# A change to a kernel

A Trainium2 kernel in raw Bass for eight cores. Each change is traced through the code before it is run; then its result is given, and at the end why.

## The inputs

From the reference program:

~~~python
D_MODEL = 1024
BATCH = 1
SEQ = 1024
DEPTH = 1
MIX_WIDTH = D_MODEL
GLA_WIDTH = MIX_WIDTH // 2
GLA_HEADS = 4
GLA_DV = GLA_WIDTH // GLA_HEADS
GLA_DK = GLA_DV // 2
GLA_GATE_RANK = 16
GLA_GATE_NORMALIZER = 16.0
GLA_CHUNK = 64
SB_WIDTH = MIX_WIDTH - GLA_WIDTH
SB_HEAD_DIM = 64
SB_HEADS = SB_WIDTH // SB_HEAD_DIM
SB_BLOCK = 128
MEM_LEN = 256
MEM_HEADS = 4
MEM_HEAD_DIM = D_MODEL // MEM_HEADS
D_FF = -(-8 * D_MODEL // (3 * 256)) * 256
RMS_EPS = 1e-6
GLA_QK_W = GLA_HEADS * GLA_DK
GLA_V_W = GLA_HEADS * GLA_DV
IN_SIZES = (GLA_QK_W, GLA_QK_W, GLA_V_W, GLA_V_W, GLA_GATE_RANK, SB_WIDTH, SB_WIDTH, SB_WIDTH)
D_IN = sum(IN_SIZES)
kernel_name = "hybrid_gla_stickbreaking_memxattn_swiglu"
_drawn_inputs = setup_inputs
def setup_inputs(seed: int = 0) -> dict:
    key = jax.random.key(seed)
    ks = jax.random.split(key, 24)
    f32 = jnp.float32
    def w(k, shape, fan_in):
        return jax.random.normal(k, (DEPTH,) + shape, f32) * (fan_in ** -0.5)
    def gain(k, n):
        return 1.0 + 0.01 * jax.random.normal(k, (DEPTH, n), f32)
    return {
        "x": jax.random.normal(ks[0], (BATCH, SEQ, D_MODEL), f32),
        "mem": jax.random.normal(ks[1], (BATCH, MEM_LEN, D_MODEL), f32),
        "mix_norm_w": gain(ks[2], D_MODEL),
        "w_in": w(ks[3], (D_MODEL, D_IN), D_MODEL),
        "w_gk_up": w(ks[4], (GLA_GATE_RANK, GLA_QK_W), GLA_GATE_RANK),
        "b_gk": 0.1 * jax.random.normal(ks[5], (DEPTH, GLA_QK_W), f32),
        "gla_norm_w": gain(ks[6], GLA_DV),
        "sb_norm_w": gain(ks[7], SB_HEAD_DIM),
        "w_out": w(ks[8], (MIX_WIDTH, D_MODEL), MIX_WIDTH),
        "xattn_norm_w": gain(ks[9], D_MODEL),
        "mem_norm_w": gain(ks[10], D_MODEL),
        "w_mq": w(ks[11], (D_MODEL, D_MODEL), D_MODEL),
        "w_mkv": w(ks[12], (D_MODEL, 2 * D_MODEL), D_MODEL),
        "mq_norm_w": gain(ks[13], MEM_HEAD_DIM),
        "mk_norm_w": gain(ks[14], MEM_HEAD_DIM),
        "w_mo": w(ks[15], (D_MODEL, D_MODEL), D_MODEL),
        "ffn_norm_w": gain(ks[16], D_MODEL),
        "w_gate_up": w(ks[17], (D_MODEL, 2 * D_FF), D_MODEL),
        "w_down": w(ks[18], (D_FF, D_MODEL), D_FF),
    }
def setup_inputs(seed=0):
    import zlib
    import numpy as np
    out = dict(_drawn_inputs(seed))
    spreads = {}
    factors = {'mix_norm_w': 4.708,
     'b_gk': 3.433,
     'gla_norm_w': 8.0,
     'sb_norm_w': 8.0,
     'xattn_norm_w': 8.0,
     'mem_norm_w': 8.0,
     'mq_norm_w': 8.0,
     'mk_norm_w': 8.0,
     'ffn_norm_w': 8.0}
    for name, (base, spread) in spreads.items():
        noise = np.random.default_rng([zlib.crc32(name.encode()), seed]).standard_normal(out[name].shape)
        drawn = base * np.exp(spread * noise) if base else spread * noise
        out[name] = __import__('jax').numpy.asarray(drawn.astype(out[name].dtype))
    for name, factor in factors.items():
        out[name] = (out[name] * factor).astype(out[name].dtype)
    return out
~~~

## The kernel

This version passes the check below. Parts that the changes do not touch are left out, as marked.

~~~python
from contextlib import ExitStack
import concourse.bass as bass
from concourse import mybir
ACT = mybir.ActivationFunctionType
ALU = mybir.AluOpType
AX = mybir.AxisListType
F32 = mybir.dt.float32
F32R = mybir.dt.float32r
BF16 = mybir.dt.bfloat16
CORES = 8
P = 128
SEQ = 1024
D = 1024
KT = D // P
TT = SEQ // P
HALF = 512
MEM = 256
DFF = 2816
# ... lines 19 to 26 left out
CHUNK = 256
NCH = DFF // CHUNK
# ... lines 29 to 33 left out
PANELS = [("vs", 4), ("gg", 4), ("qs", 4), ("qg", 2), ("vg", 4), ("ks", 4), ("mk0", 4), ("mk1", 4), ("mv0", 4),
          ("wo0", 4), ("wo1", 4), ("mq0", 4), ("mq1", 4), ("mv1", 4), ("mo0", 4), ("mo1", 4)]
for _c in range(NCH):
    PANELS.append((f"gu{_c}", 4))
    if _c >= 2:
        PANELS.append((f"dn{_c - 2}", 2))
PANELS += [(f"dn{NCH - 2}", 2), (f"dn{NCH - 1}", 2)]
def piece_table():
    first, n = {}, 0
    for name, count in PANELS:
        first[name] = n
        n += count
    return first, n
FIRST, PIECES = piece_table()
COUNT = dict(PANELS)
def piece_of(name, j):
    if name in ("gu0", "gu1"):
        return FIRST["gu0"] + j // 2 * 4 + (name == "gu1") * 2 + j % 2
    return FIRST[name] + j
# ... lines 53 to 56 left out
    for after, more in extensions:
# ... lines 58 to 61 left out
        before, s = min(f for f in free if f[1] not in only or p in only[f[1]])
# ... lines 63 to 72 left out
RAW_SLOT = slots(9, [(a, r) for a, r, _ in EXT], {13: WO0, 14: WO0, 19: MO, 20: MO})
HI_SLOT = slots(8, [(a, h) for a, _, h in EXT], {10: WO, 11: WO})
# ... lines 75 to 81 left out
HI_ON, LO_ON = split_engines()
HI_COUNT = [HI_ON[:p + 1].count(HI_ON[p]) for p in range(PIECES)]
LO_COUNT = [LO_ON[:p + 1].count(LO_ON[p]) for p in range(PIECES)]
OUT_PARTS = [(0, 0, HALF), (1, HALF, HALF + CHUNK), (1, HALF + CHUNK, 2 * HALF)]
GROUPS = [(f"kg{_t}", (7, 6, 0, 1, 2, 3, 4, 5)[_t]) for _t in range(TT)]
GROUPS += [("vs0", 7), ("vs1", 6), ("vs2", 0), ("lrT0", 4), ("lrT1", 5), ("rT", 2),
           ("gate00", 1), ("gate01", 4), ("gate10", 5), ("gate11", 7), ("vs3", 6), ("gg", 2), ("vs4", 0), ("vs5", 7),
           ("kT0", 0), ("kT1", 1), ("kT2", 3), ("kT3", 4), ("qs", 5), ("vs6", 6), ("qg", 2), ("vs7", 7),
           ("qsT", 5), ("qgT", 2), ("vg", 0), ("y0", 4), ("y1", 5), ("y2", 7), ("y3", 6)]
for _g in range(8):
    GROUPS.append((f"ks{_g}", (2, 3, 0, 4, 2, 3, 0, 1)[_g]))
    if _g == 2:
        GROUPS.append(("S", 1))
    if _g == 4:
        GROUPS += [("ga0", 5), ("ga1", 6)]
    if _g == 5:
        GROUPS += [("go0", 7), ("go1", 4)]
GROUPS += [(f"z{u}", (2, 0)[u % 2]) for u in range(UNITS)] + [(f"aT{u}", 3 + u % 2) for u in range(UNITS)]
GROUPS += [("o0", 1), ("o1", 5), ("osum0", 2)]
GROUPS += [(f"mem{g}", 6 + g % 2) for g in range(6)]
GROUPS += [("mixT0", 0), ("osum1", 0), ("wo0", 2), ("wo1", 3), ("x2T0", 0), ("kh0", 6), ("kh1", 7), ("kh2", 4), ("kh3", 5),
           ("x2T1", 1), ("mq0", 2), ("mq1", 3), ("qT0", 6), ("mem6", 4), ("qT1", 7), ("sc0", 0), ("sc1", 1), ("mem7", 5),
           ("pT0", 2), ("pT1", 3), ("ov0", 6), ("ov1", 7), ("mo0", 2), ("mo1", 3), ("x3T0", 0), ("x3T1", 1)]
GROUPS += [(f"gu{c}", 4 + c % 3) for c in range(NCH)] + [(f"hT{c}", c % 2) for c in range(NCH)] + [("dn0", 2), ("dn1", 3)]
def bank_table():
    table, had = {}, [0] * 8
    for name, bank in GROUPS:
        table[name] = (bank, had[bank])
        had[bank] += 1
    return table
BANK = bank_table()
def last_uses():
    ends = {"vs": f"vs{TT - 1}", "vg": "S", "ks": "ks7", "mk0": "mem1", "mk1": "mem3", "mv0": "mem5", "mv1": "mem7"}
    group, count, n = {}, {}, 0
    order = sorted((piece_of(name, j), name, j) for name, pieces in PANELS for j in range(pieces))
    order.sort(key=lambda piece: released(piece[0]))
    for p, name, j in order:
        if j == COUNT[name] - 1 and name[:2] != "dn":
            group[p] = ends.get(name, name)
        else:
            n += 1
            count[p] = n
    return group, count
USED_GROUP, USED_COUNT = last_uses()
class Steps:
    def __init__(self, eng, sem):
        self.eng, self.sem, self.done = eng, sem, 0
    def mark(self, ins):
        ins.then_inc(self.sem, 1)
        self.done += 1
        return self.done
    def settle(self, upto=None):
        self.eng.wait_ge(self.sem, upto or self.done)
def build(nc, io):
    with ExitStack() as ctx:
# ... lines 137 to 139 left out
        def sem(name):
            return ctx.enter_context(nc.semaphore(name))
        raw = [at(f"raw{s}", kb, [P, 1024]) for s, kb in enumerate(RAW_AT)]
        wlo = [at(f"wlo{s}", kb, [P, 1024], F32R) for s, kb in enumerate(RAW_AT)]
        whi = [at(f"whi{s}", kb, [P, 1024], F32R) for s, kb in enumerate(HI_AT)]
# ... lines 145 to 175 left out
        V = 172
# ... lines 177 to 181 left out
        xres = at("xres", V, [P, D])
# ... lines 183 to 199 left out
        hT = {"b": [at(f"hTb_{n}", X + 36 + 4 * i, [P, KT, P], F32R) for i, n in enumerate(("hi", "lo"))],
              "a": [at(f"hTa_{n}", X + 44 + 4 * i, [P, KT, P], F32R) for i, n in enumerate(("hi", "lo"))]}
        hT32 = {"b": at("hTb_32", X + 40, [P, KT, P])}
        att = [at(f"att{i}", X + 2 * i, [P, HALF]) for i in range(4)]
        brk = [at(f"brk{i}", X + 8 + 2 * i, [P, HALF]) for i in range(2)]
# ... lines 205 to 209 left out
        sgate = [at(f"sgate{i}", XN + 12 + i, [P, CHUNK]) for i in range(2)]
        hid = [at(f"hid{i}", XN + 14 + i, [P, CHUNK]) for i in range(2)]
        hidhi = [at(f"hidhi{i}", 188 + i, [P, 2, P], F32R) for i in range(2)]
        hidlo = [at(f"hidlo{i}", 190 + i, [P, 2, P], F32R) for i in range(2)]
# ... lines 214 to 230 left out
        ps_all = ctx.enter_context(nc.psum_tensor("ps_all", [P, 8, HALF], F32))
        def bank(name):
            return ps_all[:, BANK[name][0], :]
        bank_full = [sem(f"bank_full{b}") for b in range(8)]
        bank_free = [sem(f"bank_free{b}") for b in range(8)]
        raw_landed = [sem(f"raw_landed{s}") for s in range(len(RAW_AT))]
        hi_made = {e: sem(f"hi_made_{e}") for e in ("act", "dve")}
        lo_made = {e: sem(f"lo_made_{e}") for e in ("dve",)}
        w_used = sem("w_used")
        wcols_landed, wgu_landed, mem_landed = sem("wcols_landed"), sem("wgu_landed"), sem("mem_landed")
        xres_landed, out_landed = sem("xres_landed"), sem("out_landed")
        kgw_landed = [sem(f"kgw_landed{k}") for k in range(KT)]
        x_landed = [sem(f"x_landed{k}") for k in range(KT + 1)]
        xn_landed = [sem(f"xn_landed{s}") for s in range(4)]
        xn_squared, xn_used = sem("xn_squared"), sem("xn_used")
        ones_ready = sem("ones_ready")
        consts_ready, kgw_hi, kgw_lo, x_hi, x_lo = (sem(n) for n in ("consts_ready", "kgw_hi", "kgw_lo", "x_hi", "x_lo"))
        row_written, rb_landed = sem("row_written"), sem("rb_landed")
        rstd_ready, rstd8_ready, log_ready, sums_ready = (sem(n) for n in ("rstd_ready", "rstd8_ready", "log_ready", "sums_ready"))
        lr3_ready, wgu_hi, wgu_lo, decay_ready, own_keys = (sem(n) for n in ("lr3_ready", "wgu_hi", "wgu_lo", "decay_ready", "own_keys"))
        kt_made = sem("kt_made")
        kt_hi, xt_hi, xt_lo, y_hi, y_lo = (sem(n) for n in ("kt_hi", "xt_hi", "xt_lo", "y_hi", "y_lo"))
        gx_ready, ge_ready, gm_ready, gr_ready = (sem(n) for n in ("gx_ready", "ge_ready", "gm_ready", "gr_ready"))
        mem_hi, mem_lo, kcomb_ready, kr_ready, kn_ready = (sem(n) for n in ("mem_hi", "mem_lo", "kcomb_ready", "kr_ready", "kn_ready"))
        sb_brk, sb_att, sb_av = sem("sb_brk"), sem("sb_att"), sem("sb_av")
        blocks_ready, o_sq, o_r, o_hi, o_lo = (sem(n) for n in ("blocks_ready", "o_sq", "o_r", "o_hi", "o_lo"))
        hT_hi, hT_lo = sem("hT_hi"), sem("hT_lo")
# ... lines 258 to 264 stand in the diff
            eng.wait_ge(bank_full[b], n + 1)
        def wait_evacuated(eng, name):
            b, n = BANK[name]
            eng.wait_ge(bank_free[b], n + 1)
        def wait_bank(eng, name):
            b, n = BANK[name]
            if n:
                eng.wait_ge(bank_free[b], n)
        def full(name):
            return bank_full[BANK[name][0]]
        def freed(name):
            return bank_free[BANK[name][0]]
        def w_hi_of(p):
            return whi[HI_SLOT[p][0]]
        def w_lo_of(p):
            return wlo[RAW_SLOT[p][0]]
        def landed(eng, p):
            s = RAW_SLOT[p][0]
            nth = sum(RAW_SLOT[q][0] == s for q in range(p + 1))
            eng.wait_ge(raw_landed[s], 16 * nth)
        def wait_used(eng, p):
            if p in USED_GROUP:
                wait_full(eng, USED_GROUP[p])
            else:
                eng.wait_ge(w_used, USED_COUNT[p])
# ... lines 290 to 294 left out
        def down_split_in(c):
            return {NCH - 2: [NCH - 3, NCH - 2], NCH - 1: [NCH - 1], NCH: []}.get(c, [c - 1])
# ... lines 297 to 299 left out
        def column_parts(k):
            return [slice(0, HALF), slice(HALF, SEQ)] if k == 0 else [slice(0, SEQ)]
        block = ctx.enter_context(nc.Block())
        @block.sync
        def _(sp):
# ... lines 305 to 322 left out
            for k in range(KT):
                for n, c in enumerate(column_parts(k)):
# ... lines 325 to 333 left out
            pieces(FIRST["gg"], 13)
# ... lines 335 to 348 left out
            sp.dma_start(xres[:], io["x_n"][0]).then_inc(xres_landed, 16)
            pieces(FIRST["mq0"] + len(early), PIECES)
            for i, (_, a, b) in enumerate(OUT_PARTS):
                sp.wait_ge(out_ready, i + 1)
                sp.dma_start(io["out"][:, a:b], xres[:, a:b]).then_inc(out_landed, 16)
            sp.wait_ge(out_landed, 16 * len(OUT_PARTS))
        @block.gpsimd
        def _(pool):
            st = Steps(pool, pool_step)
            pool.memset(ones[:], 1.0).then_inc(ones_ready, 1)
            for t, v in ((ident, 0.0), (gmask, 1.0), (negm, MASKED)):
                st.mark(pool.memset(t[:], v))
            st.settle()
# ... lines 362 to 364 left out
            st.mark(select(ident, ALU.not_equal, 1.0))
            st.mark(select(gmask, ALU.is_ge, 0.0))
            st.mark(select(negm, ALU.is_ge, 0.0))
            st.settle()
            st.mark(pool.tensor_copy(ident_b[:], ident[:]))
# ... lines 370 to 375 left out
        def _(pe):
            def three(dst, s_hi, s_lo, m_hi, m_lo, first, last):
                pe.matmul(dst, s_hi, m_hi, start=first, stop=False, skip_group_check=True)
                pe.matmul(dst, s_lo, m_hi, start=False, stop=False, skip_group_check=True)
                return pe.matmul(dst, s_hi, m_lo, start=False, stop=last, skip_group_check=True)
            def split_ready(p):
                pe.wait_ge(hi_made[HI_ON[p]], HI_COUNT[p])
                pe.wait_ge(lo_made[LO_ON[p]], LO_COUNT[p])
            def panel_k(name, k, per):
                p, w = piece_of(name, k // per), 1024 // per
                c = slice((k % per) * w, (k % per + 1) * w)
                return p, w_hi_of(p)[:, c], w_lo_of(p)[:, c]
            def token_group(name, group, dst, s_hi, s_lo, per=2, wait_k=None, last_use=True, ks_=range(KT)):
                for k in ks_:
# ... lines 390 to 392 left out
                    if k % per == 0:
                        split_ready(p)
                    if wait_k is not None:
                        wait_k(k)
                    ins = three(dst, s_hi(k), s_lo(k), m_hi, m_lo, k == 0, k == KT - 1)
                    if k == KT - 1:
                        ins.then_inc(full(group), 1)
                    elif last_use and k % per == per - 1:
                        ins.then_inc(w_used, 1)
            def transposes(group, srcs, wait=True):
                if wait:
                    wait_bank(pe, group)
                for j, src in enumerate(srcs):
                    n = src.shape[0]
                    ins = pe.transpose(bank(group)[0:src.shape[1], j * P:j * P + n], src, ident[0:n, 0:n])
                ins.then_inc(full(group), 1)
            pe.wait_ge(ones_ready, 1)
            for _ in range(WARM_UP):
                pe.matmul(bank("kg0")[:, 0:P], ones[:], ones[:], start=True, stop=True)
            def key_product(k, t, tokens, keys, first=False, last=False):
                ins = pe.matmul(bank(f"kg{t}")[:, 0:KG], tokens[:, k, t * P:(t + 1) * P], keys[:, k, :], start=first, stop=last,
                                skip_group_check=True)
                if last:
                    ins.then_inc(full(f"kg{t}"), 1)
            def key_products(k, tiles, part):
                pe.wait_ge(x_hi, part + 1)
                pe.wait_ge(kgw_hi, k + 1)
                for t in tiles:
                    key_product(k, t, xhi, kghi, first=k == 0)
# ... lines 422 to 436 left out
            for t in range(TT):
                key_product(k, t, xhi, kghi)
                key_product(k, t, xhi, kglo)
                key_product(k, t, xlo, kghi, last=True)
# ... lines 441 to 443 left out
            def value_products(t, ks_=range(KT)):
                tk = slice(t * P, (t + 1) * P)
                token_group("vs", f"vs{t}", bank(f"vs{t}"), lambda k: xhi[:, k, tk], lambda k: xlo[:, k, tk], last_use=t == TT - 1, ks_=ks_)
            def ranks_turned():
                pe.wait_ge(consts_ready, 1)
                pe.wait_ge(lr3_ready, 1)
                for hf in range(2):
# ... lines 451 to 453 left out
                    ins.then_inc(full(f"lrT{hf}"), 1)
            def norms_turned():
                pe.wait_ge(rstd_ready, 1)
                wait_bank(pe, "rT")
                pe.transpose(bank("rT")[0:TT, 0:P], rstd[:, 0:TT], ident[:]).then_inc(full("rT"), 1)
            def gates():
                pe.wait_ge(wgu_hi, 1)
                pe.wait_ge(wgu_lo, 1)
                for f in range(2):
                    for hf in range(2):
# ... lines 464 to 466 left out
                        pe.matmul(bank(g), wgu_split[:, f * P:(f + 1) * P], lrt[:, hf * HALF:(hf + 1) * HALF], start=True,
                                  stop=True).then_inc(full(g), 1)
# ... lines 469 to 480 left out
            own("gg", "gg")
# ... lines 482 to 489 left out
            transposes("qsT", [qtok[:, j * P:(j + 1) * P] for j in range(4)])
            wait_evacuated(pe, "qg")
            pe.wait_ge(own_keys, 1)
            transposes("qgT", [qtok[:, 512 + j * P:512 + (j + 1) * P] for j in range(2)] + [kgt[:, 0, j * P:(j + 1) * P] for j in range(2)])
            own("vg", "vg", last_use=False)
            def key_group(g, ks_=range(KT)):
                f, hf = g // 2, g % 2
                for k in ks_:
                    p, s_hi, s_lo = panel_k("ks", k, 2)
                    if k == 0:
                        wait_bank(pe, f"ks{g}")
                    if g == 0 and k % 2 == 0:
                        split_ready(p)
                    c, fc = slice(hf * HALF, (hf + 1) * HALF), slice(f * P, (f + 1) * P)
                    ins = three(bank(f"ks{g}"), s_hi[:, fc], s_lo[:, fc], xhi[:, k, c], xlo[:, k, c], k == 0, k == KT - 1)
                    if g == 7 and k % 2 and k < KT - 1:
                        ins.then_inc(w_used, 1)
                    if k == KT - 1:
                        ins.then_inc(full(f"ks{g}"), 1)
            for t in range(TT - 1):
                if t in (2, 4):
# ... lines 511 to 516 stand in the diff
                for k in range(KT):
                    y, kc = f"y{k // 2}", slice(k * P, (k + 1) * P)
                    if t == 0:
                        wait_bank(pe, y)
                    ins = three(bank(y)[:, (k % 2) * 256:(k % 2 + 1) * 256], xthi[t % 2][:, kc], xtlo[t % 2][:, kc], ktokhi[:, t, :],
                                ktoklo[:, t, :], t == 0 and k % 2 == 0, t == TT - 2)
                    if t == TT - 2 and k % 2:
# ... lines 524 to 530 stand in the diff
                    pe.wait_ge(y_hi, k // 2 + 1)
                    pe.wait_ge(y_lo, k // 2 + 1)
                p, m_hi, m_lo = panel_k("vg", k, 2)
                for pr in range(2):
                    c, fc = slice(pr * 256, (pr + 1) * 256), slice(pr * P, (pr + 1) * P)
                    ins = three(bank("S")[:, c], yhi[:, k, fc], ylo[:, k, fc], m_hi[:, c], m_lo[:, c], k == 0 and pr == 0, k == KT - 1)
                if k == KT - 1:
                    ins.then_inc(full("S"), 1)
                elif k % 2:
                    ins.then_inc(w_used, 1)
            def gla_scores(a, b):
                for n in range(a, b):
                    pr, sub = n // NSUB, n % NSUB
                    if n == 0:
                        pe.wait_ge(gm_ready, 1)
                        wait_bank(pe, "ga0")
                        wait_bank(pe, "ga1")
                    c = slice(pr * P + sub * SUB, pr * P + (sub + 1) * SUB)
                    for r in range(2):
                        rows = slice(64 * r, 64 * r + 64)
                        ins = pe.matmul(bank(f"ga{r}")[:, c], kx[rows, pr, sub, :], qx[rows, 0, pr, sub * SUB:(sub + 1) * SUB], start=True,
                                        stop=True)
                        if n == 2 * NSUB - 1:
                            ins.then_inc(full(f"ga{r}"), 1)
            def gla_outputs():
# ... lines 556 to 567 left out
                for pr in range(2):
                    for r in range(2):
                        rows = slice(64 * r, 64 * r + 64)
                        ins = pe.matmul(dst(r, pr), qx[rows, 1, pr, :], state[rows, pr, :], start=False, stop=True, skip_group_check=True)
                        if pr == 1:
                            ins.then_inc(full(f"go{r}"), 1)
            for g in range(3, 8):
                for k in range(KT):
                    key_group(g, [k])
# ... lines 577 to 580 left out
            def scores(d):
                pr, hf = d // 2, d % 2
                units, c = (2 * d, 2 * d + 1), slice(hf * HALF, (hf + 1) * HALF)
# ... lines 584 to 588 left out
                for r, u in enumerate(units):
                    rows = slice(SBD * r, SBD * r + SBD)
                    ins = pe.matmul(bank(f"z{u}"), qsT[rows, pr, :], ks[rows, pr, c], start=True, stop=hf == 1, skip_group_check=True)
                    if hf == 1:
                        ins.then_inc(full(f"z{u}"), 1)
                if hf == 0:
                    for u in units:
                        pe.matmul(bank(f"z{u}")[:, 0:P], ident_b[:], negm_b[:], start=False, stop=True,
                                  skip_group_check=True).then_inc(full(f"z{u}"), 1)
# ... lines 598 to 601 left out
            def values(d):
# ... lines 603 to 617 left out
                ins.then_inc(full(o) if d % 4 == 3 else sb_av, 1)
            def output_sums(n):
# ... lines 620 to 622 left out
                pe.matmul(bank(f"osum{n}")[:, 0:2 * P], ones[:], osq[:, 2 * P * n:2 * P * (n + 1)], start=True,
                          stop=True).then_inc(full(f"osum{n}"), 1)
            def memory_group(g, ks_=range(KT)):
                name = ("mk0", "mk1", "mv0", "mv1")[g // 2]
                tk = slice((g % 2) * P, (g % 2 + 1) * P)
# ... lines 628 to 677 left out
            transposes("x2T0", [xres[:, k * P:(k + 1) * P] for k in range(4)])
# ... lines 679 to 684 left out
            transposes("x2T1", [xres[:, k * P:(k + 1) * P] for k in range(4, 8)])
# ... lines 686 to 691 left out
            for n in range(2):
# ... lines 693 to 700 left out
                ins.then_inc(full(f"sc{n}"), 1)
            for n in range(2):
                memory_group(7, range(6 * n, 6 + 2 * n))
                pe.wait_ge(p_ready, n + 1)
                transposes(f"pT{n}", [prob[:, h, m * P:(m + 1) * P] for h in range(2 * n, 2 * n + 2) for m in range(2)])
            for n in range(2):
                for g in range(4 + 2 * n, 6 + 2 * n):
                    wait_evacuated(pe, f"mem{g}")
                wait_evacuated(pe, f"pT{n}")
                wait_bank(pe, f"ov{n}")
                for k in range(4 * n, 4 * n + 4):
                    for m in range(2):
                        ins = pe.matmul(bank(f"ov{n}")[:, (k % 4) * P:(k % 4 + 1) * P], vmem[:, m, k * P:(k + 1) * P],
                                        probt[:, 2 * (k // 2) + m, :], start=m == 0, stop=m == 1, skip_group_check=True)
                ins.then_inc(full(f"ov{n}"), 1)
            token_out("mo0", "ov", "a")
            token_out("mo1", "ov", "a", range(0, 4))
            wait_evacuated(pe, "mo0")
            transposes("x3T0", [xres[:, k * P:(k + 1) * P] for k in range(4)])
            token_out("mo1", "ov", "a", range(4, 8))
            def down(c):
                pe.wait_ge(f_hi, c + 1)
                wait_evacuated(pe, f"hT{c}")
                last = c == NCH - 1
                for f, n in [(f, n) for n in range(2) for f in range(2)] if last else [(f, n) for f in range(2) for n in range(2)]:
                    p = piece_of(f"dn{c}", f)
# ... lines 727 to 732 stand in the diff
                    if last and f == 1:
# ... lines 734 to 739 stand in the diff
            token_out("gu1", "x3", "b", range(0, 4))
            for c in range(NCH + 2):
                if c < NCH:
                    token_out(f"gu{c}", "x3", "b", range(4 if c < 2 else 0, KT))
                if 1 <= c <= NCH:
                    wait_evacuated(pe, f"gu{c - 1}")
                    transposes(f"hT{c - 1}", [hid[(c - 1) % 2][:, f * P:(f + 1) * P] for f in range(2)])
                if c >= 2:
                    down(c - 2)
        @block.scalar
        def _(act):
            st = Steps(act, act_step)
            def high(name, first=0, count=None):
                for j in range(first, COUNT[name] if count is None else first + count):
                    p = piece_of(name, j)
                    if HI_ON[p] == "act":
                        landed(act, p)
                        may_write_hi(act, p)
                        act.activation(w_hi_of(p)[:], raw[RAW_SLOT[p][0]][:], ACT.Identity).then_inc(hi_made["act"], 1)
            def squares(a, b):
                for t in range(a, b):
                    act.wait_ge(xn_landed[t % 4], 16 * (t // 4 + 1))
                    act.activation(xn[t % 4][:], xn[t % 4][:], ACT.Square, accum_out=ssq[:, t:t + 1]).then_inc(xn_squared, 1)
            def inverse_root(dst, ln, src, scale, ready):
                st.mark(act.activation(ln, src, ACT.Ln, bias=EPS, scale=scale))
                st.settle()
# ... lines 766 to 768 left out
            for k in range(KT):
                for n, c in enumerate(column_parts(k)):
                    act.wait_ge(x_landed[k + KT * n], 16)
                    act.activation(xhi[:, k, c], xraw[:, k, c], ACT.Identity, scale=wcols[:, WC_MIX + k:WC_MIX + k + 1]).then_inc(x_hi, 1)
                    if n == 0:
                        act.wait_ge(kgw_landed[k], 16)
                        act.activation(kghi[:, k, :], kgraw[:, k, :], ACT.Identity).then_inc(kgw_hi, 1)
            act.wait_ge(wgu_landed, 16)
            act.activation(wgu_split[:], wgu[:], ACT.Identity).then_inc(wgu_hi, 1)
            high("vs")
            for t in range(1, TT, 2):
                wait_full(act, f"kg{t}")
                act.activation(lr[:, t, :], bank(f"kg{t}")[:, 256:KG], ACT.Copy)
                act.activation(kgt[:, t, :], bank(f"kg{t}")[:, 0:256], ACT.Copy).then_inc(freed(f"kg{t}"), 1)
            squares(0, TT)
            act.wait_ge(xn_squared, TT)
            inverse_root(rstd[:, 0:TT], lnv[:, 0:TT], ssq[:, 0:TT], 1.0 / D, rstd_ready)
            def value_tile(t):
                wait_full(act, f"vs{t}")
                act.activation(vs[:, t, :], bank(f"vs{t}"), ACT.Identity, scale=rstd[:, t:t + 1]).then_inc(freed(f"vs{t}"), 1)
            act.wait_ge(rstd_ready, 1)
            value_tile(0)
            value_tile(1)
            high("gg", 0, 2)
# ... lines 793 to 798 stand in the diff
                    wait_full(act, g)
                    act.activation(pre[:, f, hf * HALF:(hf + 1) * HALF], bank(g), ACT.Identity,
                                   bias=wcols[:, WC_BGK + f:WC_BGK + f + 1]).then_inc(freed(g), 1)
            wait_full(act, "rT")
# ... lines 803 to 815 stand in the diff
            act.dma_start(rb[:], rstd_row.rearrange("t p -> (t p)").unsqueeze(0).to_broadcast([P, SEQ])).then_inc(rb_landed, 16)
            value_tile(2)
            value_tile(3)
            high("qs", 0, 2)
            act.wait_ge(sums_ready, 1)
            act.activation(gt[:, :, 0:PRIOR], gt[:, :, 0:PRIOR], ACT.Exp, scale=1.0 / 16).then_inc(decay_ready, 1)
            value_tile(4)
            high("qs", 2)
            value_tile(5)
            for t in range(TT - 1):
                act.wait_ge(kt_made, t + 1)
                act.activation(ktokhi[:, t, :], kgt[:, t + 1, :], ACT.Identity).then_inc(kt_hi, 1)
            wait_full(act, "gg")
            act.activation(gout[:], bank("gg"), ACT.Silu, scale=rstd[:, 0:1]).then_inc(freed("gg"), 1)
            act.preload_act_table_set("natural_log_exp_and_others")
            high("qg")
            wait_full(act, "qs")
            act.wait_ge(rstd8_ready, 1)
            act.activation(qtok[:, 0:512], bank("qs"), ACT.Identity, scale=rstd8).then_inc(freed("qs"), 1)
            value_tile(6)
            wait_full(act, "qg")
# ... lines 837 to 843 left out
            high("vg")
# ... lines 845 to 849 left out
            high("ks")
# ... lines 851 to 860 left out
            high("mk0")
            for h in range(GH):
                wait_full(act, f"go{h % 2}")
                n = st.mark(act.activation(gsq[:, h, :], bank(f"go{h % 2}")[:, h // 2 * GDV:(h // 2 + 1) * GDV], ACT.Square,
                                           accum_out=gss[:, h:h + 1]))
            st.settle(n)
# ... lines 867 to 870 left out
            def memory_out(g):
                wait_full(act, f"mem{g}")
                dst = (kraw if g < 4 else vmem)[:, g % 2, (g // 2 % 2) * HALF:(g // 2 % 2 + 1) * HALF]
# ... lines 874 to 894 left out
            def key_squares(n):
                for g in (n, n + 2):
                    wait_evacuated(act, f"mem{g}")
                for h in range(4):
                    i = 4 * n + h
                    done = st.mark(act.activation(ksq[:, i, :], kraw[:, n, h * 256:(h + 1) * 256], ACT.Square, accum_out=kss[:, i:i + 1]))
# ... lines 901 to 906 left out
            def turned_high(which, n):
                buf, g, c = "a" if which in ("mix", "ov") else "b", turned_group(which, n), slice(4 * n, 4 * n + 4)
# ... lines 909 to 919 left out
            def outputs_root(n):
                c, g = slice(2 * P * n, 2 * P * (n + 1)), f"osum{n}"
# ... lines 922 to 930 left out
            for d in range(UNITS // 2):
# ... lines 932 to 938 left out
                if d < 2:
                    high("mk1", 2 * d, 2)
                if d == 2:
                    high("mv0", 2, 2)
                if d in (3, 4):
                    high("wo0", 2 * d - 6, 2)
                if d in (5, 6):
                    high("wo1", d - 5, 1)
# ... lines 947 to 952 left out
            st.settle(krs_due)
            inverse_root(krs, kln, kss, 1.0 / 256, kr_ready)
            outputs_root(0)
            high("wo1", 2, 1)
# ... lines 957 to 960 left out
            high("wo1", 3, 1)
# ... lines 962 to 968 left out
            high("mq0")
            def sum_of_squares(n, sums, squared):
                act.activation(osq[:], xres[:, n * HALF:(n + 1) * HALF], ACT.Square,
# ... lines 972 to 975 left out
            high("mq1", 0, 2)
# ... lines 977 to 980 left out
            high("mq1", 2)
            act.wait_ge(x2_ss, 1)
            inverse_root(r2, x2ln, x2s[:, 2:3], 1.0 / D, r2_ready)
            high("mv1")
# ... lines 985 to 999 left out
            high("mo0")
# ... lines 1001 to 1013 left out
            high("mo1", 0, 1)
            turned_high("ov", 0)
            turned_high("ov", 1)
            high("mo1", 1)
            high("gu0", 0, 2)
            high("gu1", 0, 1)
# ... lines 1020 to 1022 left out
            high("gu1", 1, 1)
            turned_high("x3", 0)
            high("gu0", 2)
# ... lines 1026 to 1028 left out
            high("gu1", 2, 1)
# ... lines 1030 to 1033 left out
            high("gu1", 3)
            high("gu2", 0, 1)
            act.wait_ge(r3_ready, 1)
            def gate(c):
# ... lines 1038 to 1040 left out
                act.activation(sgate[c % 2][:], bank(f"gu{c}")[:, 0:CHUNK], ACT.Silu, scale=r3).then_inc(f_gate, 1)
            def hidden_high(c):
                wait_full(act, f"hT{c}")
                if c >= 2:
                    wait_used(act, FIRST[f"dn{c - 2}"] + 1)
                act.activation(hidhi[c % 2][:].rearrange("p f t -> p (f t)"), bank(f"hT{c}")[:, 0:CHUNK], ACT.Identity).then_inc(f_hi, 1)
            gate(0)
            high("gu2", 1)
            for c in range(1, NCH + 1):
                if c < NCH:
                    gate(c)
                hidden_high(c - 1)
                for n in down_split_in(c):
                    high(f"dn{n}")
                if c + 2 < NCH:
                    high(f"gu{c + 2}")
        @block.vector
        def _(dve):
            st = Steps(dve, dve_step)
            def low(name, first=0, count=None):
                for j in range(first, COUNT[name] if count is None else first + count):
                    p = piece_of(name, j)
                    if HI_ON[p] == "dve":
                        landed(dve, p)
                        may_write_hi(dve, p)
                        dve.tensor_copy(w_hi_of(p)[:], raw[RAW_SLOT[p][0]][:]).then_inc(hi_made["dve"], 1)
                    if LO_ON[p] == "dve":
                        dve.wait_ge(hi_made[HI_ON[p]], HI_COUNT[p])
                        dve.tensor_tensor(w_lo_of(p)[:], raw[RAW_SLOT[p][0]][:], w_hi_of(p)[:].bitcast(F32),
                                          ALU.subtract).then_inc(lo_made["dve"], 1)
            dve.wait_ge(wcols_landed, 16)
            for k in range(KT):
                dve.wait_ge(kgw_hi, k + 1)
                dve.tensor_tensor(kglo[:, k, :], kgraw[:, k, :], kghi[:, k, :].bitcast(F32), ALU.subtract).then_inc(kgw_lo, 1)
                for n, c in enumerate(column_parts(k)):
# ... lines 1076 to 1079 left out
            lo_rows = slice(2 * RANK, 3 * RANK)
# ... lines 1081 to 1093 left out
            scaled = st.mark(dve.tensor_tensor(lrs[:], lr[:], rstd[:, 0:TT].unsqueeze(2).to_broadcast([P, TT, RANK]), ALU.mult))
            st.settle(scaled)
            st.mark(dve.tensor_copy(lr3[:, :, 2 * RANK:3 * RANK], lrs[:]))
            high_part = st.mark(dve.tensor_copy(lr3[:, :, 0:RANK], lrs[:]))
            st.settle(high_part)
# ... lines 1099 to 1101 left out
            st.mark(dve.tensor_tensor(rstd_sq, rstd[:, 0:TT], rstd[:, 0:TT], ALU.mult))
            dve.tensor_scalar(kgt[:, 0, :], kgt[:, 0, :], rstd[:, 0:1], None, ALU.mult).then_inc(own_keys, 1)
            low("gg")
            dve.wait_ge(log_ready, 1)
            st.mark(dve.scalar_tensor_tensor(out=pre[:], in0=pre[:], scalar=0.0, in1=gt[:], op0=ALU.min, op1=ALU.subtract))
            st.mark(dve.memset(csum[:, :, 0:1], 0.0))
            st.settle()
            st.mark(dve.memset(gt[:, :, 0:1], 0.0))
            for f in range(2):
                ins = dve.tensor_tensor_scan(out=gt[:, f, 1:PRIOR], data0=pre[:, f, P:SEQ - 1], data1=pre[:, f, P:SEQ - 1],
                                             initial=0.0, op0=ALU.add, op1=ALU.bypass)
            ins.then_inc(sums_ready, 1)
            for f in range(2):
                st.mark(dve.tensor_tensor_scan(out=csum[:, f, 1:P + 1], data0=pre[:, f, 0:P], data1=pre[:, f, 0:P], initial=0.0,
                                               op0=ALU.add, op1=ALU.bypass))
# ... lines 1117 to 1122 left out
            def decayed_low(t):
                wait_full(dve, "kT3")
                dve.wait_ge(kt_hi, t + 1)
                ins = dve.tensor_tensor(ktoklo[:, t, :], kgt[:, t + 1, :], ktokhi[:, t, :].bitcast(F32), ALU.subtract)
                if t % 2 or t == TT - 2:
                    ins.then_inc(freed(f"kT{t // 2}"), 1)
            st.settle()
# ... lines 1130 to 1148 left out
            def key_tile(g):
                f, c = g // 2, slice((g % 2) * HALF, (g % 2 + 1) * HALF)
# ... lines 1151 to 1168 left out
            for pr in range(2):
                for r in range(2):
                    rows = slice(64 * r, 64 * r + 64)
                    ins = dve.tensor_copy(state[rows, pr, :], bank("S")[rows, pr * 256 + r * P:pr * 256 + (r + 1) * P])
# ... lines 1173 to 1175 left out
            st.mark(dve.tensor_tensor(kx[:], cex.unsqueeze(2).to_broadcast([P, 2, NSUB, P]),
                                      ref.unsqueeze(3).to_broadcast([P, 2, NSUB, P]), ALU.subtract))
            st.mark(dve.tensor_tensor(qx[:, 0].rearrange("p a (s j) -> p a s j", j=SUB), ref.unsqueeze(3).to_broadcast([P, 2, NSUB, SUB]),
                                      cex.rearrange("p a (s j) -> p a s j", j=SUB), ALU.subtract))
            st.mark(dve.tensor_tensor(qx[:, 1], csum[:, :, P:P + 1].to_broadcast([P, 2, P]), cex, ALU.subtract))
            st.mark(dve.memset(qx[:, 2], 0.0))
            st.settle()
# ... lines 1183 to 1197 left out
            for h in (0, 2, 1, 3):
                g = gout[:, h * GDV:(h + 1) * GDV]
                ins = dve.scalar_tensor_tensor(out=g, in0=bank(f"go{h % 2}")[:, h // 2 * GDV:(h // 2 + 1) * GDV], scalar=grs[:, h:h + 1],
# ... lines 1201 to 1208 left out
            st.mark(dve.tensor_tensor(kcomb, wcols[:, WC_MQ:WC_MQ + 2], wcols[:, WC_MK:WC_MK + 2], ALU.mult))
            st.settle()
# ... lines 1211 to 1214 left out
            def break_weight(u):
                left = stick[u % 2][:, u // 2 % 2 * HALF:(u // 2 % 2 + 1) * HALF]
                st.settle(scanned[u])
                wait_evacuated(dve, f"z{u}")
                dve.tensor_tensor(att[u % 4][:], att[u % 4][:], left, ALU.mult).then_inc(sb_att, 1)
            for s in stick:
                st.mark(dve.memset(s[:, 0:1], 1.0))
            st.settle()
            def running_product(u):
                dve.wait_ge(sb_brk, u + 1)
                a, run = u // 2 % 2 * HALF, stick[u % 2]
                n = HALF - 1 if a else HALF
                before = run[:, a:a + 1] if a else 1.0
                scanned[u] = st.mark(dve.tensor_tensor_scan(out=run[:, a + 1:a + n + 1], data0=brk[u % 2][:, 0:n],
# ... lines 1229 to 1246 left out
            def turned_low(which, n):
                buf = "a" if which in ("mix", "ov") else "b"
                dve.wait_ge(hT_hi, HT_HALF[which] + n + 1)
                c = slice(4 * n, 4 * n + 4)
                dst, high_part = hT[buf][1][:, c, :], hT[buf][0][:, c, :].bitcast(F32)
                if buf == "a":
# ... lines 1253 to 1255 left out
                    if which == "mix":
                        ins = dve.scalar_tensor_tensor(out=dst, in0=src, scalar=wcols[:, WC_GLA:WC_GLA + 1], in1=high_part, op0=ALU.mult,
                                                       op1=ALU.subtract)
                    else:
                        ins = dve.tensor_tensor(dst, src, high_part, ALU.subtract)
# ... lines 1261 to 1263 left out
            def outputs_scaled(n):
                c = slice(2 * P * n, 2 * P * (n + 1))
                dve.wait_ge(o_r, n + 1)
                dve.tensor_tensor(ors[:, c], bank(f"o{n}")[:, 0:2 * P], ors[:, c], ALU.mult).then_inc(freed(f"o{n}"), 1)
            def outputs_low(n):
                k = slice(4 + 2 * n, 6 + 2 * n)
# ... lines 1270 to 1281 left out
            def residual(group, n):
                wait_full(dve, group)
                c = slice(n * HALF, (n + 1) * HALF)
                dve.tensor_tensor(xres[:, c], xres[:, c], bank(group), ALU.add).then_inc(freed(group), 1)
            def query_half(n):
                wait_full(dve, f"mq{n}")
                dve.tensor_copy(q_sb[:, n * HALF:(n + 1) * HALF], bank(f"mq{n}")).then_inc(freed(f"mq{n}"), 1)
# ... lines 1289 to 1300 left out
            dve.tensor_tensor(x2s[:, 2:3], x2s[:, 0:1], x2s[:, 1:2], ALU.add).then_inc(x2_ss, 1)
            low("mq1", 1)
            dve.wait_ge(r2_ready, 1)
            st.mark(dve.tensor_tensor(r2sq, r2, r2, ALU.mult))
# ... lines 1305 to 1309 left out
            st.settle()
# ... lines 1311 to 1315 left out
            for n in range(2):
                wait_full(dve, f"sc{n}")
                h = slice(2 * n, 2 * n + 2)
                st.mark(dve.tensor_reduce(mx[:, h], bank(f"sc{n}").rearrange("p (h m) -> p h m", h=2), AX.X, ALU.max))
                st.settle()
# ... lines 1321 to 1323 left out
            st.mark(dve.reciprocal(rden, den))
            st.settle()
            for n in range(2):
                h = slice(2 * n, 2 * n + 2)
# ... lines 1328 to 1341 left out
            dve.tensor_tensor(x3s[:, 2:3], x3s[:, 0:1], x3s[:, 1:2], ALU.add).then_inc(x3_ss, 1)
            low("gu0", 2, 1)
            turned_low("x3", 1)
            low("gu0", 3)
            low("gu1", 2)
            dve.wait_ge(r3_ready, 1)
            def hidden(c):
                dve.wait_ge(f_gate, c + 1)
                wait_full(dve, f"gu{c}")
                if c >= 2:
                    wait_full(dve, f"hT{c - 2}")
                dve.scalar_tensor_tensor(out=hid[c % 2][:], in0=bank(f"gu{c}")[:, CHUNK:2 * CHUNK], scalar=r3, in1=sgate[c % 2][:],
                                         op0=ALU.mult, op1=ALU.mult).then_inc(freed(f"gu{c}"), 1)
            def hidden_low(c):
                dve.wait_ge(f_hi, c + 1)
                dve.tensor_tensor(hidlo[c % 2][:].rearrange("p f t -> p (f t)"), bank(f"hT{c}")[:, 0:CHUNK],
                                  hidhi[c % 2][:].rearrange("p f t -> p (f t)").bitcast(F32), ALU.subtract).then_inc(freed(f"hT{c}"), 1)
            hidden(0)
            low("gu2")
            for c in range(1, NCH + 1):
                if c < NCH:
                    hidden(c)
                hidden_low(c - 1)
                for n in down_split_in(c):
# ... lines 1366 to 1373 stand in the diff
    import numpy as np
    def rows(w):
        return np.asarray(w)[0]
    def panel(w, col, width):
        per = 1024 // width
        w = w[:, col:col + width].reshape(KT // per, per, P, width)
        return w.transpose(0, 2, 1, 3).reshape(KT // per, P, 1024)
    w_in, w_gu, w_dn = rows(inputs["w_in"]), rows(inputs["w_gate_up"]), rows(inputs["w_down"])
    w_mkv = rows(inputs["w_mkv"])
    made = {"gg": panel(w_in, COL_GG, 512), "qs": panel(w_in, COL_QS, 512), "qg": panel(w_in, COL_QG, 256),
            "vs": panel(w_in, COL_VS, 512), "vg": panel(w_in, COL_VG, 512), "ks": panel(w_in, COL_KS, 512)}
    for n in range(2):
        made[f"mk{n}"] = panel(w_mkv, n * HALF, HALF)
        made[f"mv{n}"] = panel(w_mkv, D + n * HALF, HALF)
        made[f"wo{n}"] = panel(rows(inputs["w_out"]), n * HALF, HALF)
        made[f"mq{n}"] = panel(rows(inputs["w_mq"]), n * HALF, HALF)
        made[f"mo{n}"] = panel(rows(inputs["w_mo"]), n * HALF, HALF)
    for c in range(NCH):
        both = np.concatenate([w_gu[:, c * CHUNK:(c + 1) * CHUNK], w_gu[:, DFF + c * CHUNK:DFF + (c + 1) * CHUNK]], axis=1)
        made[f"gu{c}"] = panel(both, 0, 2 * CHUNK)
        made[f"dn{c}"] = w_dn[c * CHUNK:(c + 1) * CHUNK].reshape(2, P, D)
    order = sorted((piece_of(name, j), name, j) for name, count in PANELS for j in range(count))
    weights = np.stack([made[name][j] for _, name, j in order])
# ... lines 1397 to 1412 left out
    for core in range(CORES):
# ... lines 1414 to 1430 left out
~~~

## The check

Each version is built for the chip and then run in the instruction-level simulator with its race detector on. The run must end, and the outputs must be finite and agree with the reference within bounds. A version can fail by a data race, a semaphore race, a deadlock, NaN or inf, wrong values, a read of memory that it has not written, or a refusal by the build. The simulator fills memory that was never written with NaN and refuses most reads of bytes that still belong to an earlier tile. The race detector takes semaphore waits and drains, with what follows from them, as order. Queue order serves between TensorE's matmuls and transposes, except in the row-tile case below; on another engine it does not order a compute instruction's write after an earlier compute instruction's read, whatever the distance. It also counts as data races, when nothing orders them, two engines on one PSUM bank and 32-partition quadrant, reads included; two matmuls from different row tiles of one tiling mode into one bank and quadrant; and two Pool instructions in which different Q7 cores both read or both write the same 16 partitions, the cores being counted from each operand's start partition. A wait on an engine's compute instruction covers its earlier compute instructions. Most reads of SBUF or PSUM bytes last written under another tensor's name are refused, padding included.

## Change 1, to the kernel above

~~~diff
--- before.py
+++ after.py
@@ -258,7 +258,7 @@
         x2_sq, x2_ss, r2_ready = sem("x2_sq"), sem("x2_ss"), sem("r2_ready")
         q_sq, rq_arg, rq_ln, rq_ready, nb_ready, p_ready = (sem(n) for n in ("q_sq", "rq_arg", "rq_ln", "rq_ready", "nb_ready", "p_ready"))
         x3_sq, x3_ss, r3_ready = sem("x3_sq"), sem("x3_ss"), sem("r3_ready")
-        f_gate, f_hi, out_ready = sem("f_gate"), sem("f_hi"), sem("out_ready")
+        f_gate, f_hi, out_ready, dn_third_quarter = sem("f_gate"), sem("f_hi"), sem("out_ready"), sem("dn_third_quarter")
         act_step, dve_step, pool_step = sem("act_step"), sem("dve_step"), sem("pool_step")
         def wait_full(eng, name):
             b, n = BANK[name]
@@ -511,6 +511,8 @@
                     key_group(0, range(0, 5) if t == 2 else range(5, KT))
                 if t in (4, 6):
                     key_group(1, range(0, 3) if t == 4 else range(3, KT))
+                if t == 6:
+                    key_group(2, range(0, 2))
                 pe.wait_ge(xt_hi, t + 1)
                 pe.wait_ge(xt_lo, t + 1)
                 wait_evacuated(pe, f"kT{t // 2}")
@@ -524,7 +526,7 @@
                         ins.then_inc(full(y), 1)
                 if t < TT - 2:
                     ins.then_inc(xn_used, 1)
-            key_group(2)
+            key_group(2, range(2, KT))
             wait_bank(pe, "S")
             for k in range(KT):
                 if k % 2 == 0:
@@ -727,6 +729,8 @@
                     split_ready(p)
                     if c == 0 and f == 0:
                         wait_bank(pe, f"dn{n}")
+                    if last and n == 1:
+                        continue
                     cc = slice(n * HALF, (n + 1) * HALF)
                     ins = three(bank(f"dn{n}"), hidhi[c % 2][:, f, :], hidlo[c % 2][:, f, :], w_hi_of(p)[:, cc], w_lo_of(p)[:, cc],
                                 c == 0 and f == 0, last and f == 1)
@@ -734,6 +738,14 @@
                         ins.then_inc(full(f"dn{n}"), 1)
                     if not last and n == 1:
                         ins.then_inc(w_used, 1)
+                if last:
+                    for quarter in range(2):
+                        for f in range(2):
+                            p = piece_of(f"dn{c}", f)
+                            qc, cc = slice(quarter * CHUNK, (quarter + 1) * CHUNK), slice(HALF + quarter * CHUNK, HALF + (quarter + 1) * CHUNK)
+                            ins = three(bank("dn1")[:, qc], hidhi[c % 2][:, f, :], hidlo[c % 2][:, f, :], w_hi_of(p)[:, cc],
+                                        w_lo_of(p)[:, cc], False, f == 1)
+                        ins.then_inc(full("dn1") if quarter else dn_third_quarter, 1)
             token_out("gu0", "x3", "b", range(0, 4))
             wait_evacuated(pe, "mo1")
             transposes("x3T1", [xres[:, k * P:(k + 1) * P] for k in range(4, 8)])
@@ -793,6 +805,7 @@
             for hf in range(2):
                 wait_full(act, f"lrT{hf}")
                 act.activation(lrt[:, hf * HALF:(hf + 1) * HALF], bank(f"lrT{hf}")[0:3 * RANK, :], ACT.Copy).then_inc(freed(f"lrT{hf}"), 1)
+            high("gg", 2, 1)
             for f in range(2):
                 for hf in range(2):
                     g = f"gate{f}{hf}"
@@ -803,13 +816,13 @@
             act.activation(rrow[:], bank("rT")[0:TT, 0:P], ACT.Copy).then_inc(freed("rT"), 1)
             wait_evacuated(act, "rT")
             act.dma_start(rstd_row, rrow[:]).then_inc(row_written, 16)
+            high("gg", 3)
             for f in range(2):
                 for hf in range(2):
                     wait_evacuated(act, f"gate{f}{hf}")
             st.mark(act.activation(gt[:], pre[:], ACT.Abs))
             st.settle()
             st.mark(act.activation(gt[:], gt[:], ACT.Exp, scale=-1.0))
-            high("gg", 2)
             st.settle()
             act.activation(gt[:], gt[:], ACT.Ln, bias=1.0).then_inc(log_ready, 1)
             act.wait_ge(row_written, 16)
@@ -1366,8 +1379,11 @@
                     low(f"dn{n}")
                 if c + 2 < NCH:
                     low(f"gu{c + 2}")
-            for n, a, b in OUT_PARTS:
-                wait_full(dve, f"dn{n}")
+            for i, (n, a, b) in enumerate(OUT_PARTS):
+                if i == 1:
+                    dve.wait_ge(dn_third_quarter, 1)
+                else:
+                    wait_full(dve, f"dn{n}")
                 dve.tensor_tensor(xres[:, a:b], xres[:, a:b], bank(f"dn{n}")[:, a - n * HALF:b - n * HALF],
                                   ALU.add).then_inc(out_ready, 1)
 def lay_out(inputs):
~~~

### Trace

1. Inventory, in diff order.
 - Hunk a adds semaphore `dn_third_quarter`.
 - Hunk b adds `key_group(2, range(0, 2))` on PE at t == 6, touching PSUM group `ks2`, the `ks` panel and `xhi`/`xlo`.
 - Hunk c cuts the later call to `key_group(2, range(2, KT))`.
 - Hunk d makes `down(c)` skip n == 1 when c is last.
 - Hunk e rebuilds that part in two 256-column halves of `dn1`, incrementing `dn_third_quarter` and then `full("dn1")`.
 - Hunks f, g and h move `high("gg", 2)` on ACT: piece 2 goes before the gate evacuations, piece 3 goes after the `rstd_row` DMA, and the old call goes.
 - Hunk i makes DVE wait on `dn_third_quarter` for `OUT_PARTS[1]`.

2. Hunk a. Is the new semaphore clean? One increment site is printed, on the last matmul of quarter 0, and one wait, `dve.wait_ge(dn_third_quarter, 1)`. Only one increment can meet a threshold of 1, and nothing clears it. One more does not look like a space problem.

3. Hunk b. Which bank does `ks2` take, and who had it before? For g = 2, `(2, 3, 0, 4, 2, 3, 0, 1)[2]` gives bank 0. Going back through GROUPS, the previous bank 0 entry is `("vg", 0)`: y0 to y3 hold 4, 5, 7, 6, while ks0 and ks1 hold 2 and 3. At k == 0 the group runs `wait_bank(pe, f"ks{g}")`, so PE waits for the evacuation of `vg`. `own("vg", ...)` is issued by PE before the loop, so its filling precedes this wait. The evacuation lines are among those left out, so whether that evacuator first needs something from t = 6 cannot be read here. The two calls that use ks0 and ks1 at t = 2 and 4 wait for their own banks, not for bank 0, so they do not settle it.

4. Does g = 2 read split `ks` pieces that are ready? `split_ready(p)` runs only for g == 0 at even k. `key_group(0, range(0, 5))` at t = 2 covers k = 0, 2, 4, and `range(5, KT)` at t = 4 covers k = 6. By t = 6 all four pieces have been waited for. At t = 6 the order is ks1 with k = 3 to 7, then ks2 with k = 0, 1, both after those waits on the same engine. The pieces are released by `ks7`, or by `w_used` at g == 7, which comes later.

5. Does splitting ks2 harm its accumulation? k = 0 passes `start` true in bank 0. The products at t = 6 go to y0..y3 in banks 4, 5, 7 and 6, so no other `start` clears bank 0 before k = 2. The later call runs k = 2 to 7, with `stop` and `full("ks2")` at k = 7. Each k occurs once, and `S` in bank 1 is separate. The sum is complete.

6. Hunks f, g and h. Is any `gg` piece lost, or made out of order? Already done is `high("gg", 0, 2)`, j = 0, 1. Then `high("gg", 2, 1)` gives range(2, 3), and `high("gg", 3)` gives range(3, 4). FIRST["gg"] is 4, so the pieces are 4, 5, 6, 7, all before `high("qs", 0, 2)`. The counts in `HI_COUNT` therefore still name the same increments. DVE's `low("gg")` waits on those counts before subtracting, and they now arrive earlier.

7. Can the earlier position of piece 6 stall ACT in a cycle? It waits through `landed(act, p)` and `may_write_hi`. SP issues `pieces(FIRST["gg"], 13)` in a block of its own. The body of `may_write_hi` and the SP pacing are left out. With eight ordinary hi slots, pieces 0 to 7 fit as first occupants of them, so no earlier weight release is evidently needed. PE's gate groups need `wgu_hi` and `wgu_lo`, plus `lrt`, which ACT evacuates before the moved call. Nothing printed makes piece 6 wait for a gate evacuation. The Abs/Exp/Ln chain keeps both of its `st.settle()` calls; with the `high` removed between them the second simply waits for the Exp.

8. Hunk d. For c = 10 the pair order is (0,0), (1,0), (0,1), (1,1) as (f, n). The first two write `dn0` in bank 2, and `last and f == 1` increments `full("dn0")` on the second. The n = 1 trips run `split_ready(p)` and then `continue`. The `w_used` increment was conditional on `not last`, so no count is lost. `full("dn1")` would have come from the skipped trip and now comes from hunk e.

9. Hunk e values. Quarter 0: `qc` = 0:256, `cc` = 512:768, f = 0 then 1. Quarter 1: `qc` = 256:512, `cc` = 768:1024. Both pass start False, so they add to partial sums written for c = 0 to 9, whose bits were set by full-width matmuls. The `hidhi[0]`/`hidlo[0]` rows and the weight columns match those of the skipped trip. The arithmetic is the former sum in another order of issue. `full("dn1")` rises once, after quarter 1.

10. Hunk i against hunk e. Which PSUM does each engine touch once `dn_third_quarter` is 1? `OUT_PARTS[1]` is `(1, HALF, HALF + CHUNK)` = (1, 512, 768), so DVE reads `bank("dn1")[:, 0:256]`. `dn1` is in bank 3. Since `ps_all` is `[P, 8, HALF]` in F32, one index is 512 × 4 = 2048 bytes, exactly one physical bank. Both quarters lie in it, on all 128 partitions.

11. Is DVE's read ordered against PE's quarter 1? PE marks the last quarter 0 matmul, then issues six more, `three` twice, writing columns 256:512 of bank 3. There is no wait between them. DVE is released by that mark and issues a `tensor_tensor` reading bank 3. Its wait for the end of quarter 1, `wait_full(dve, "dn1")`, comes only at i = 2, after this read. PE does not wait for DVE. So neither precedes the other. The Trainium skill (PSUM page) states that a TensorE write and a VectorE read on one bank and quadrant collide even at disjoint columns, and that guarding has to be by bank, not address. Columns 0:256 against 256:512 is therefore no defence.

12. Could DVE's earlier add at i = 0 hold it back until PE ends? It waits only `full("dn0")`, and its reads are in bank 2. That is a matter of timing, not a semaphore order. No DVE instruction before i = 1 waits on anything after quarter 0. In all four quadrants the pair stays unordered, whatever the schedule.

13. Does something else fail first? The open places are the unseen `vg` evacuation (step 3) and the unseen hi and raw release waits (step 7). Neither shows a fault in the printed lines. The values would be right if the collision were absent, so F is not indicated. The certain fault is the one in step 11, at the kernel's end, where the race detector should report PE's quarter 1 writes against DVE's third-quarter add in bank 3. The forecast is a data race by PSUM bank conflict.

Verdict before the run: it fails with a data race (chance of passing: 3 in 100).

### Result

The version failed with a data race.

~~~text
PsumBankConflict: PSUM bank conflict (core 0): DVE READ(ps_all) and the earlier PE WRITE(ps_all) both use PSUM bank 3, partitions 0-31, and nothing orders them: the earlier instruction is PE instruction #1947 and engine DVE is only synchronized with PE instructions through #1941.
Prior Instruction I-3287 :  PE Matmult out=[dt.float32@ps_all_set+1792:[[4096, 128], [1, 256]]] in=[dt.float32r@wlo5_81_set+768:[[1024, 128], [1, 256]], dt.float32r@hidhi0_199_set+128:[[256, 128], [1, 128]]] start_tensor_calc=False stop_tensor_calc=True tile_size=(128, 128) tile_position=(0, 0)  update:S[bank_full3]++1
Current Instruction I-4877 : DVE TensorTensor wait:S[dn_third_quarter]>=1 out=[dt.float32@xres_159_set+512:[[1024, 128], [1, 256]]] in=[dt.float32@xres_159_set+512:[[1024, 128], [1, 256]], dt.float32@ps_all_set+1536:[[4096, 128], [1, 256]]] op=AluOpType.add  update:S[out_ready]++1
~~~

## Trying a fix

Step 11 found it: in the message, PE #1947 writes `ps_all`+1792, bank 3, with `bank_full3`; DVE, released by `dn_third_quarter` and synchronized only through #1941, reads +1536. The repair tried here uses separate banks; bank 1 is idle after `hT9`, whose release is printed and already awaited.

~~~diff
--- before.py
+++ after.py
@@ -103,5 +103,5 @@
            ("x2T1", 1), ("mq0", 2), ("mq1", 3), ("qT0", 6), ("mem6", 4), ("qT1", 7), ("sc0", 0), ("sc1", 1), ("mem7", 5),
            ("pT0", 2), ("pT1", 3), ("ov0", 6), ("ov1", 7), ("mo0", 2), ("mo1", 3), ("x3T0", 0), ("x3T1", 1)]
-GROUPS += [(f"gu{c}", 4 + c % 3) for c in range(NCH)] + [(f"hT{c}", c % 2) for c in range(NCH)] + [("dn0", 2), ("dn1", 3)]
+GROUPS += [(f"gu{c}", 4 + c % 3) for c in range(NCH)] + [(f"hT{c}", c % 2) for c in range(NCH)] + [("dn0", 2), ("dn1", 3), ("dn2", 1)]
 def bank_table():
     table, had = {}, [0] * 8
@@ -740,11 +740,12 @@
                         ins.then_inc(w_used, 1)
                 if last:
+                    wait_bank(pe, "dn2")
                     for quarter in range(2):
                         for f in range(2):
                             p = piece_of(f"dn{c}", f)
-                            qc, cc = slice(quarter * CHUNK, (quarter + 1) * CHUNK), slice(HALF + quarter * CHUNK, HALF + (quarter + 1) * CHUNK)
-                            ins = three(bank("dn1")[:, qc], hidhi[c % 2][:, f, :], hidlo[c % 2][:, f, :], w_hi_of(p)[:, cc],
-                                        w_lo_of(p)[:, cc], False, f == 1)
-                        ins.then_inc(full("dn1") if quarter else dn_third_quarter, 1)
+                            cc = slice(HALF + quarter * CHUNK, HALF + (quarter + 1) * CHUNK)
+                            ins = three(bank(f"dn{quarter + 1}")[:, 0:CHUNK], hidhi[c % 2][:, f, :], hidlo[c % 2][:, f, :], w_hi_of(p)[:, cc],
+                                        w_lo_of(p)[:, cc], quarter == 1 and f == 0, f == 1)
+                        ins.then_inc(full("dn2") if quarter else dn_third_quarter, 1)
             token_out("gu0", "x3", "b", range(0, 4))
             wait_evacuated(pe, "mo1")
@@ -1381,10 +1382,15 @@
                     low(f"gu{c + 2}")
             for i, (n, a, b) in enumerate(OUT_PARTS):
-                if i == 1:
+                src = bank(f"dn{n}")[:, a - n * HALF:b - n * HALF]
+                if i == 0:
+                    wait_full(dve, "dn0")
+                elif i == 1:
                     dve.wait_ge(dn_third_quarter, 1)
                 else:
-                    wait_full(dve, f"dn{n}")
-                dve.tensor_tensor(xres[:, a:b], xres[:, a:b], bank(f"dn{n}")[:, a - n * HALF:b - n * HALF],
-                                  ALU.add).then_inc(out_ready, 1)
+                    st.mark(dve.tensor_tensor(xres[:, a:b], xres[:, a:b], src, ALU.add))
+                    st.settle()
+                    wait_full(dve, "dn2")
+                    src = bank("dn2")[:, 0:CHUNK]
+                dve.tensor_tensor(xres[:, a:b], xres[:, a:b], src, ALU.add).then_inc(out_ready, 1)
 def lay_out(inputs):
     import numpy as np
~~~

After `dn_third_quarter` PE writes only bank 1, while DVE reads only bank 3 until `full("dn2")`. The fourth quarter is the bank 3 sum for chunks 0 to 9 plus the bank 1 product for chunk 10; `st.settle()` orders the two in-place adds. `wait_bank` needs no new release, since `hT9` frees bank 1. Columns 256:512 of bank 3 are read without a last `stop`, as part of each `z` bank already is. A hidden later fault seems unlikely. Chance of passing: 91 in 100.

The patched version passed the check.

The run confirms that the bank 3 conflict is gone and that the sums agree; the patched version was not run on a chip. This cures the fault, keeps every hunk's aim, and gives up bank 1 plus one DVE add and settle. The forecast says "as part of each `z` bank already is". That is true only for `hf == 0`: the `z` matmul has `stop=hf == 1`, so the other units stop every column.

## Why change 1 failed

The deciding rule is in the Trainium skill's PSUM page and in the check: a TensorE write and a VectorE read that nothing orders conflict on one bank and quadrant, even at disjoint columns. A chip would be harmed whenever the accesses overlap in time: that page gives `PSUM_COLLISION`, status 1004 and mostly wrong data for the read. Before the change, `full("dn1")` came only after the last write to bank 3 and guarded both parts.

The trace in hindsight. Step 11 decided it, with step 10's bank arithmetic; both hold.

Step 3 left the unseen evacuation of `vg` open, and step 7 rested on the left-out body of `may_write_hi` and on a guess that pieces 0 to 7 fit as first occupants. The patched version keeps the early `key_group(2, range(0, 2))` and the moved `high("gg", ...)` calls and passed, so under this check both doubts close.

To carry over. When one PSUM result is handed over in parts, map each part's columns to its 2 KiB bank, and check that neither PE nor any other engine has an access to that bank and quadrant that is unordered with the reader released by the semaphore.
